# Token trunk: spatial gating, HGRN recurrence, forgetting attention and convolutional feed-forward

A Trainium2 kernel in Tile, and a series of changes to it. Each change is traced through the code, then its result is given.

The kernel runs a stack of layers over 256 tokens of width 2048: `mixer_ab` with spatial gating and a gated recurrence, `mixer_c` with attention under forget gates, and `ffn` with short convolutions. Weights stream in by DMA and most are split into F32R high and low halves, and TensorE sums three partial products into PSUM banks. VectorE, ScalarE and GpSimd do the normalisation, gating and softmax work between the matmuls. Side work is written as Python generators that `tick()` advances one step at a time, so the yields fix where each piece stands in the code. Tile orders reads against writes and hands out slots per tag, and `tc.add_manual_dep` adds ordering edges on top.

## The inputs

The reference program's inputs, by name, type and shape:

~~~text
x: float32 [1, 256, 2048]
mix_norm: float32 [2, 2048]
ab_w_in: float32 [1, 2048, 6144]
ab_sp_w: float32 [1, 8, 128, 128]
ab_sp_b: float32 [1, 8, 128]
ab_v_norm: float32 [1, 1024]
hgrn_gamma: float32 [3, 1024]
hgrn_o_norm: float32 [1, 128]
ab_w_out: float32 [1, 2048, 2048]
c_w_in: float32 [1, 2048, 8208]
c_b_f: float32 [1, 16]
c_q_norm: float32 [1, 128]
c_k_norm: float32 [1, 128]
c_w_out: float32 [1, 2048, 2048]
ffn_norm: float32 [2, 2048]
ffn_w_up: float32 [2, 2048, 11264]
ffn_conv_w: float32 [2, 3, 11264]
ffn_conv_b: float32 [2, 11264]
ffn_w_down: float32 [2, 5632, 2048]
~~~

## The kernel

This version passes the check below. Parts that the changes do not touch are left out, as marked.

~~~python
import math
from contextlib import ExitStack
import concourse.bass as bass
import concourse.tile as tile
from concourse import mybir
from concourse._compat import with_exitstack
F32 = mybir.dt.float32
F32R = mybir.dt.float32r
U16 = mybir.dt.uint16
AF = mybir.ActivationFunctionType
ALU = mybir.AluOpType
AX = mybir.AxisListType
P = 128
S = 256
D = 2048
KT = D // P
NH = 8
CH = 16
HID = 5632
HT = HID // P
STEPS = ((3, 1), (3, 1), (3, 2), (2, 0))
BLK = 32
LAG = 6
FORGET = 4
PAIR = 5
WAIT = 4
PACE = 4
EPS = 1e-6
WARM = 8
FETCH = {0: (0, 1), 1: (1, 1), 2: (2, 2), 4: (4, 2), 6: (6, 2), 8: (8, 2), 10: (10, 2), 12: (12, 2), 14: (14, 2)}
LANE = 64
SMALL = 4
LEVELS = (64, 32, 16, 8, 4, 2, 1)
NL = len(LEVELS)
MCOLS = 2 * (NL + 1) * P
C_MIX, C_FFN, C_GAM = 0, 32, 64
C_ON, C_VN, C_QN, C_KN, C_BF = 88, 89, 97, 98, 99
C_CW = 100
C_CB = C_CW + 2 * 3 * 2 * HT
NPP = C_CB + 2 * 2 * HT
K_ID, K_TRI, K_CM, K_REV = 0, 128, 256, 384
NK = K_REV + P
LNEXP = "natural_log_exp_and_others"
TABLE = {AF.Ln: LNEXP, AF.Exp: LNEXP, AF.Sigmoid: "sigmoid_and_others",
         AF.Gelu: "gelu_and_others", AF.Silu: "silu_and_others"}
@with_exitstack
def tile_trunk(ctx: ExitStack, tc: tile.TileContext, x, pp_d, cst_d, mlev_d, msk_d,
               w_v, w_f, w_g, w_i, w_q, w_u, w_abo, w_cf, w_cqkv, w_cg, w_co, w_up, w_dn, spw_d, spb_d, out):
    nc = tc.nc
    V, SC, PE = nc.vector, nc.scalar, nc.tensor
    cp = ctx.enter_context(tc.tile_pool(name="cp", bufs=1))
    wp = ctx.enter_context(tc.tile_pool(name="wp", bufs=4))
    apool = ctx.enter_context(tc.tile_pool(name="ap", bufs=KT))
    tp = ctx.enter_context(tc.tile_pool(name="tp", bufs=2))
    pm = ctx.enter_context(tc.tile_pool(name="pm", bufs=4, space=bass.MemoryType.PSUM))
    count = [0]
    def nm(base):
        count[0] += 1
        return f"{base}_{count[0]}"
    xT = []
    xload = []
    for c0, n in ((0, 1), (1, 1), (2, 2), (4, 2), (6, 2), (8, 4), (12, 4)):
        t = cp.tile([P, n, S], F32, tag=f"x{c0}", name=f"x{c0}")
# ... lines 64 to 66 left out
    pp = cp.tile([P, -(-NPP // LANE) * LANE], F32, tag="pp", name="pp")
    cst = cp.tile([P, K_REV], F32, tag="cst", name="cst")
    ones = cp.tile([P, P], F32, tag="ones", name="ones")
    one1 = cp.tile([P, LANE], F32, tag="one1", name="one1")[:, 0:1]
# ... lines 71 to 76 left out
    def act(out_, in_, func, **kw):
        name = TABLE.get(func)
        if name is not None and name != epoch["set"]:
            ld = SC.preload_act_table_set(name)
            for o in epoch["ops"]:
                tc.add_manual_dep(ld.ins, o.ins.name, order, reason="table order")
            epoch.update(set=name, load=ld, ops=[ld])
        r = SC.activation(out_, in_, func, **kw)
        if name is not None:
            tc.add_manual_dep(r.ins, epoch["load"].ins.name, order, reason="table order")
            epoch["ops"].append(r)
        return r
    def view(ap, off, *dims):
        return bass.AP(ap.tensor, ap.offset + off, [list(ap.ap[0])] + [list(d) for d in dims])
    def back(ap):
        return view(ap, P - 1, (-1, P))
    def turned(ap):
        return view(ap, 0, (1, 2), (2, P))
    def in_turn2(ap):
        return view(ap, 0, (1, P), (P, 2))
    def bank():
        return psum["pool"].tile([P, 512], F32, tag="px", name=nm("px"), bufs=psum["banks"])
    def banks(stack, n):
        psum.update(pool=stack.enter_context(tc.tile_pool(name=nm("px"), bufs=1, space=bass.MemoryType.PSUM)), banks=n)
        return psum["pool"]
# ... lines 102 to 104 left out
    def tick():
        steps[0] += 1
        while queue and len(flight) < depth[0]:
            flight.append(queue.pop(0))
        for g in list(flight):
            if next(g, flight) is flight:
                flight.remove(g)
    depth = [2]
    def start(g):
        if next(g, g) is not g:
            flight.append(g)
    warm = pm.tile([P, 512], F32, tag="pm", name="warm")
    for i in range(WARM):
        PE.matmul(warm[:, 0:P], ones, ones, start=True, stop=True)
    def drain():
        while flight or queue:
            tick()
    deep = {"pool": None, "turn": 0, "dma": None}
    def in_turn(r):
        if deep["dma"] is not None:
            tc.add_manual_dep(r.ins, deep["dma"].ins.name, order, reason="queue order")
        deep["dma"] = r
    def fetch_x(k):
        if k in FETCH:
            c0, n = FETCH[k]
            t, i, _ = part[c0]
            in_turn(nc.sync.dma_start(t[:, i:i + n], x[:, c0:c0 + n, :]))
    def three(n):
# ... lines 133 to 139 left out
        w = wpool.tile([P, n], F32, tag="w", name=nm("w"), bufs=nw)
        wh = pool.tile([P, n], F32R, tag="wh", name=nm("wh"), bufs=ns)
        wl = pool.tile([P, n], F32R, tag="wl", name=nm("wl"), bufs=ns)
        return w, wh, wl
    def halves(w, wh, wl):
        r = deep["wh"] = SC.activation(wh, w, AF.Copy)
        deep["wl"] = V.tensor_tensor(wl, w, wh.bitcast(F32), ALU.subtract)
        return r
    before = {}
    def in_order(what, r):
        if what in before:
            tc.add_manual_dep(r.ins, before[what].ins.name, order, reason="piece order")
        before[what] = r
    def weights(src, n, rows=None):
        w, wh, wl = three(n)
        in_order("w", nc.sync.dma_start(w if rows is None else w.rearrange("p (m c) -> p m c", m=rows), src))
        halves(w, wh, wl)
        for what in ("wh", "wl"):
            in_order(what, deep[what])
        return wh, wl
    def by_two(t, i):
        return view(t, i * 512, (1, 256), (256, 2))
    def to_two(ps):
        return view(ps, 0, (2, 256), (1, 2))
    def to_rows(ps):
        return view(ps, 0, (256, 2), (2, P), (1, 2))
    def cols2(ap):
        return ap.rearrange("p (b c) -> p b c", b=2)
    def cols4(ap):
        return ap.rearrange("p (a b c) -> p a b c", a=2, b=2)
    def of_two(ps):
        return view(ps, 0, (1, 2), (2, 256))
    def of_rows(ps):
        return view(ps, 0, (1, 2), (256, 2), (2, P))
    def by_rows(t, i):
        return view(t, i * P, (2 * P, 2), (1, P), (4 * P, 2))
    def project_first(wsrc, norm, then):
        ps = [[pm.tile([P, 512], F32, tag="pm", name=nm("pm")) for _ in range(2)] for _ in range(2)]
        def piece(k, c, g, wh, wl, ks, T):
            for i in ks:
                a = norm.a[k + i]
                for j, (o, t) in enumerate(((0, wh), (0, wl), (S, wh))):
                    PE.matmul(to_two(ps[g][T]), a[:, o + T * P:o + (T + 1) * P], by_two(t, i),
                              start=k + i + j == 0, stop=k + i == KT - 1 and j == 2)
# ... lines 184 to 234 left out
    def project(wsrc, acts, chunks=(8, 8), k0=0, run=2, parts=None):
        ps = pm.tile([P, 512], F32, tag="pm", name=nm("pm"))
# ... lines 237 to 252 left out
    def project_tok(wsrc, norm, room=None):
        ps = [pm.tile([P, 512], F32, tag="pm", name=nm("pm")) for _ in range(2)]
# ... lines 255 to 273 left out
    def project_four(w4, acts, n, k0=0, ks=None, ps=None, more=False):
        begun = ps is not None
        ps = ps or [pm.tile([P, 512], F32, tag="pm", name=nm("pm")) for _ in range(2)]
# ... lines 277 to 290 left out
        return ps
    def transposed(src, tmp, dst, queues=(nc.sync, nc.gpsimd)):
        blocks(src, tmp)
        moves(tmp, dst, queues)
    def blocks(src, tmp):
        for T in range(2):
            V.transpose(tmp.rearrange("p (b m i t) -> p b m i t", b=4, m=4, t=2)[:, :, :, :, T],
                        src(T).rearrange("p (m b j) -> p b m j", m=4, b=4))
    def moves(tmp, dst, queues=(nc.sync, nc.gpsimd), rows=range(4)):
        n = 2 * BLK
        for a in rows:
            for b in range(4):
                queues[(a + b) % len(queues)].dma_start(dst[BLK * b:BLK * (b + 1), :, a * n:(a + 1) * n],
                                  tmp[BLK * a:BLK * (a + 1), b * 4 * n:(b + 1) * 4 * n]
                                  .rearrange("p (m r) -> p m r", m=4))
    def split(dst, src, gain=None, eng=SC, turn=False):
        if turn:
            h, lo = (dst[:, i * S:(i + 1) * S].rearrange("p (t n) -> p t n", t=2) for i in range(2))
# ... lines 309 to 324 left out
    def held(r, last="wh"):
        tc.add_manual_dep(r.ins, deep[last].ins.name, order, reason="not before")
    def split_pairs(dst, src, gain=None):
        src = view(src, 0, (2, 2), (1, 2), (4, P // 2))
        h, lo = (dst[:, i * S:(i + 1) * S].rearrange("p (t u n) -> p t u n", t=2, u=2) for i in range(2))
        r = SC.activation(h, src, AF.Copy, scale=1.0 if gain is None else gain)
        if gain is None:
            V.tensor_tensor(lo, src, h.bitcast(F32), ALU.subtract)
        else:
            for t in range(2):
                V.scalar_tensor_tensor(lo[:, t], src[:, t], gain, h[:, t].bitcast(F32), ALU.mult, ALU.subtract)
        return r
    def rsq(dst, src, n):
        tag = "sq" if dst.shape[-1] == S else "rm"
        cols = dst.shape[-1] if dst.shape[-1] == S else LANE // math.prod(dst.shape[1:-1])
        m, t = (tp.tile(list(dst.shape[:-1]) + [max(cols, dst.shape[-1])], F32, tag=tag, name=nm(n_))
                [..., 0:dst.shape[-1]] for n_ in ("rm", "rt"))
        V.tensor_scalar(m, src, 1.0 / n, EPS, ALU.mult, ALU.add)
        act(dst, m, AF.Ln)
        act(dst, dst, AF.Exp, scale=-0.5)
        V.scalar_tensor_tensor(t, dst, -0.5, dst, ALU.mult, ALU.mult)
        V.tensor_tensor(t, t, m, ALU.mult)
        V.scalar_tensor_tensor(dst, t, 1.5, dst, ALU.add, ALU.mult)
    def sumsq(dst, src, sq):
        V.tensor_tensor(sq, src, src, ALU.mult)
        V.tensor_reduce(dst, sq.rearrange("p (h d) -> p h d", d=P), AX.X, ALU.add)
    class Norm:
        def __init__(self, col, turn=False):
            self.col = col
            self.turn = turn
            self.Rt = None
            self.a = [None] * KT
            self.acc = cp.tile([P, S], F32, tag="acc", name=nm("acc"), bufs=2)
            self.n = 0
        def feed_split(self, k, eng=SC):
            a = apool.tile([P, 512], F32R, tag="a", name=nm("a"), bufs=KT)
            split(a, xT[k], pp[:, self.col + k:self.col + k + 1], eng, self.turn)
            self.a[k] = a
        def feed_square(self, k, eng=None):
            if self.n == 0:
                r = SC.activation(self.acc, xT[k], AF.Square)
            else:
                sq = tp.tile([P, S], F32, tag="sq", name=nm("sq"))
                r = SC.activation(sq, xT[k], AF.Square)
            if "mm" not in deep:
                tc.add_manual_dep(r.ins, deep["hold"].ins.name, order, reason="not before")
            if self.n:
                (eng or V).tensor_tensor(self.acc, self.acc, sq, ALU.add)
            self.n += 1
        def feed(self, k):
            self.feed_split(k)
            self.feed_square(k)
        def finish_tok(self):
            p2 = bank()
            for T in range(2):
                lhs = self.acc[:, T * P:(T + 1) * P] if not self.turn else view(self.acc, T, (2, P))
                r = PE.matmul(p2[:, 2 * T:2 * T + 2], lhs, ones[:, 0:2], start=True, stop=True)
                if "mm" in deep:
                    tc.add_manual_dep(r.ins, deep["mm"].ins.name, order, reason="not before")
            Rt = cp.tile([P, LANE], F32, tag="Rt", name=nm("Rt"), bufs=2)[:, 0:2]
# ... lines 385 to 387 left out
            self.Rt = Rt
    def add_four(q, ps, z, tmp, dst, nxt, halves=1, queues=(nc.sync, nc.gpsimd)):
        for T in range(2):
            SC.activation(cols4(z[:, T]), of_rows(ps[T]), AF.Copy)
# ... lines 392 to 410 left out
    def mixer_ab(norm):
        es = ExitStack()
        hp = es.enter_context(tc.tile_pool(name="hp", bufs=1))
        px = banks(es, 2)
        def quad(n):
            return hp.tile([P, 512], F32R, tag="two", name=nm(n), bufs=2 * NH)
        def keep(n):
            return hp.tile([P, S], F32, tag="mg" if n == "mg" else "lf", name=nm(n), bufs=NH)
        gv = []
        def finish():
            for k in range(KT):
                norm.feed_square(k)
                if k % 2:
                    yield
            for _ in norm.finish_tok():
                pass
        for g, ps in enumerate(project_first(w_v, norm, lambda: queue.append(finish()))):
            v = hp.tile([P, 2, 512], F32, tag="tok", name=nm("gv"), bufs=2)
# ... lines 429 to 436 left out
        A = norm.a
        def fetch_late(*args, behind="wh"):
            r = SC.dma_start(*args)
            tc.add_manual_dep(r.ins, deep[behind].ins.name, order, reason="queue order")
        fetch_late(cst, cst_d[:, 0:K_REV], behind="hold")
        fetch_late(pp[:, C_FFN:C_CW], pp_d[:, C_FFN:C_CW], behind="hold")
        def wide(n):
            return hp.tile([P, 1024], F32, tag="QK", name=nm(n), bufs=2)
# ... lines 445 to 448 left out
        msk = hp.tile([P, NL * P], U16, tag="msk", name="msk")
        kst = hp.tile([P, NL - 1, 2, P], F32, tag="E", name="kst", bufs=2).rearrange("p a b c -> p (a b c)")[:, 0:NL * P]
        fetch_late(kst, msk_d)
        near, tri = kst[:, (NL - 1) * P:NL * P], cst[:, K_TRI:K_TRI + P]
        two = hp.tile([P, 2, P], F32, tag="pairs", name="pairs")
        def tables():
            held(V.tensor_copy(msk, kst), "wl")
            nc.gpsimd.tensor_tensor(two[:, 0], near, tri, ALU.mult)
            nc.gpsimd.tensor_tensor(two[:, 1], near, two[:, 0], ALU.subtract)
            nc.gpsimd.tensor_tensor(two, two, ident.unsqueeze(1).to_broadcast([P, 2, P]), ALU.add)
        mg = [keep("mg") for _ in range(NH)]
        def tied(r):
            tc.add_manual_dep(r.ins, deep["last"].ins.name, order, reason="not before")
            return r
        def mix(h, ps):
            for c in range(2):
                d0 = (h % 4) * P
                tied(PE.matmul(ps[:, c * P:(c + 1) * P], gv[h // 4][:, c, d0:d0 + P], wt[0][:, h],
                               start=True, stop=True))
            yield
            V.scalar_tensor_tensor(mg[h].rearrange("p (c t) -> p c t", c=2),
                                   ps[:, 0:S].rearrange("p (c t) -> p c t", c=2),
                                   pp[:, C_VN + h:C_VN + h + 1],
                                   wt[1][:, h].unsqueeze(1).to_broadcast([P, 2, P]),
                                   ALU.mult, ALU.add)
        ss = hp.tile([P, LANE], F32, tag="ss", name="ss")
        def mixes():
            def sums(g, T):
                i = (2 * g + T) * 4
                j = hp.tile([P, 512], F32, tag="junk", name=nm("junk"), bufs=1)
                held(V.tensor_tensor(j, gv[g][:, T], gv[g][:, T], ALU.mult), "wl")
                V.tensor_reduce(ss[:, i:i + 4], j.rearrange("p (h d) -> p h d", d=P), AX.X, ALU.add)
            halves_ = [(g, T) for g in (1, 0) for T in range(2)]
            for i, (g, T) in enumerate(halves_):
                yield
                held(act(cols2(gv[g][:, T]), of_two(last[T]) if g else cols2(gv[0][:, T]), AF.Gelu,
# ... lines 485 to 493 left out
            for g in range(2):
                yield
                for T in range(2):
                    i = (2 * g + T) * 4
                    v4 = gv[g][:, T].rearrange("p (h d) -> p h d", d=P)
                    held(V.tensor_tensor(v4, v4, ss[:, i:i + 4].unsqueeze(2).to_broadcast([P, 4, P]),
                                         ALU.mult), "wl")
            yield
            held(V.tensor_tensor(wt[0], wt[0], tri.unsqueeze(1).to_broadcast([P, NH, P]), ALU.mult), "wl")
            yield
            yield
            for h in range(0, NH, 2):
                ps = bank()
                both = [mix(h + i, ps[:, i * S:(i + 1) * S]) for i in range(2)]
                for m in both:
# ... lines 509 to 513 left out
        gm = hp.tile([P, LANE], F32, tag="gm", name="gm")
# ... lines 515 to 518 left out
        def bound():
            V.tensor_tensor(mx, g3[0], g3[1], ALU.max)
            V.tensor_tensor(mx, mx, g3[2], ALU.max)
            for i in range(3):
                V.tensor_tensor(e3[i], g3[i], mx, ALU.subtract)
            act(ge, ge, AF.Exp)
            V.tensor_tensor(omlb, e3[1], e3[2], ALU.add)
            V.tensor_tensor(sm_, omlb, e3[0], ALU.add)
            V.reciprocal(sm_, sm_)
            V.tensor_tensor(omlb, omlb, sm_, ALU.mult)
# ... lines 529 to 532 left out
        def gates(j, z):
            for _ in range(LAG):
                yield
            for i in range(4):
                l = keep("lf")
                t = hp.tile([P, 4, P], F32, tag="two", name=nm("kq"), bufs=2 * NH)
# ... lines 539 to 546 left out
        for j in range(2):
            ps = project_four(w_f[4 * j:4 * j + 4], A, KT)
            z, tmp = (hp.tile([P, 1024], F32, tag="E", name=nm(n), bufs=2) for n in ("zf", "tmp"))
            for T in range(2):
                SC.activation(cols4(z[:, T * 512:(T + 1) * 512]), of_rows(ps[T]), AF.Copy, scale=Rt[:, T:T + 1])
            t = hp.tile([P, 1024], F32, tag="o", name=nm("turn"), bufs=2)
# ... lines 553 to 555 left out
        depth[0] = 5
        itoks, left, os_ = [], [NH], []
        sos = hp.tile([P, LANE], F32, tag="so", name="sos")[:, 0:2 * NH].rearrange("p (j t h) -> p j t h", j=2, t=2)
        H = P // 2
        sts = [hp.tile([P, 2, P], F32, tag=f"st{i}", name=f"st{i}") for i in range(4)]
        for st in sts:
            V.memset(st, 0.0)
        within = [px.tile([P, n], F32, tag=f"lv{i}", name=f"lv{i}") for i, n in enumerate((512, 512))]
        for w in within:
            V.memset(w, 0.0)
        first = [0]
        def hgrn(h):
            l, t = lf[h], kq[h]
            d0 = (h % 4) * P
            while steps[0] < first[0]:
                yield
            first[0] = steps[0] + PACE
            yield
            held(SC.activation(l, l, AF.Identity, bias=lb[:, h:h + 1], scale=omlb[:, h:h + 1]))
            st = sts[h % 4]
            kd = hp.tile([P, 2, P], F32, tag="kd", name=nm("kd"), bufs=1)
            later, kb = view(l, 1, (P - 1, 2), (2, H)), view(kd, 1, (P - 1, 2), (2, H))
            held(V.reciprocal(kb, later), "wl")
            SC.activation(view(kd, 0, (P + 1, 2), (2, H)), view(t, 0, (3 * P + 1, 2), (2, H)), AF.Copy)
            nc.gpsimd.tensor_tensor(kb, kb, view(t, 1, (3 * P - 1, 2), (2, H)), ALU.mult)
            qs = view(t, 2 * P + 1, (-P - 1, 2), (2, H))
            nc.gpsimd.tensor_tensor(qs, qs, later, ALU.mult)
            tots = hp.tile([P, S], F32, tag="tot", name=nm("tot"), bufs=2)
            tot = {1: l}
            for n in reversed(LEVELS[1:]):
                m = P // n
                tot[2 * n] = tots[:, S - 2 * m:S - m]
                nc.gpsimd.tensor_tensor(tot[2 * n], view(tot[n], 0, (2, m)), view(tot[n], 1, (2, m)), ALU.mult)
            yield
            dg = within[1][:, P:3 * P].rearrange("p (a b) -> p a b", a=2)
            for T in range(2):
                for r in range(0, P, BLK):
                    tied(PE.matmul(dg[r:r + BLK, T, r:r + BLK], kd[:, T, r:r + BLK], t[:, 2 - T, r:r + BLK],
                                   start=True, stop=True))
            V.tensor_tensor(st, dg, two, ALU.mult)
            yield
            qs = view(t, 2 * P, (1 - P, 2), (2, H))
            V.tensor_tensor(qs, qs, view(l, 0, (P + 1, 2), (2, H)), ALU.mult)
            E = hp.tile([P, NL - 1, 2, P], F32, tag="E", name=nm("E"), bufs=2)
            for li in reversed(range(NL)):
                n = LEVELS[li]
                m = P // n
                for sl in range(2 if n > 1 else 0):
                    to = P + n if sl else 3 * P + n
                    SC.activation(E[:, li, sl].rearrange("p (b two n) -> p b two n", two=2, n=n),
                                  view(t, P * sl, (2 * n, 64 // n), (to, 2), (1, n)), AF.Copy)
                if li:
                    both = view(t, 0, (2 * P + n, 2), (2 * n, P // n), (1, n))
                    V.tensor_tensor(both, both, view(tot[n], 1, (-1, 2), (2, m), (0, n)), ALU.mult)
                else:
                    even = view(t, 0, (P, 2), (1, n))
                    V.tensor_tensor(even, even, view(tot[n], 1, (m, 2), (0, n)), ALU.mult)
                if n in (4, 16):
                    yield
            for _ in range(5):
                yield
            xps = bank()
            tied(PE.matmul(xps[:, 0:P], t[:, 0], t[:, 1], start=True, stop=True))
            places = [(xps, P)] + [(within[0], i * P) for i in range(4)] + [(within[1], 0)]
            for li in reversed(range(NL - 1)):
                for r in range(0, P, BLK):
                    o, n = (H - r // H * H, H) if li == 0 else (r ^ BLK if li == 1 else r, BLK)
                    d, c = places[li]
                    c += o if li else 0
                    deep["last"] = tied(PE.matmul(d[r:r + BLK, c:c + n], E[:, li, 0, r:r + BLK], E[:, li, 1, o:o + n],
                                                  start=True, stop=True))
            s128 = hp.tile([P, P], F32, tag="s128", name=nm("s128"), bufs=3)
            SC.activation(back(s128), xps[:, 0:P], AF.Copy)
            for r in (0, H):
                SC.activation(st[r:r + H, r // H, H - r:P - r], xps[r:r + H, P:P + H], AF.Copy)
            for li in (1, *reversed(range(2, NL - 1))):
                n = LEVELS[li]
                d, c = places[li]
                sv = view(st[:, 1], 0, (2 * n, 64 // n), (n - P, 2), (1, n))
                V.copy_predicated(sv, *(t_.rearrange("p (b two n) -> p b two n", two=2, n=n)
                                        for t_ in (msk[:, li * P:(li + 1) * P], d[:, c:c + P])))
            s1 = hp.tile([P, P], F32, tag="s1", name=nm("s1"), bufs=2)
            SC.activation(back(s1), st[:, 1], AF.Copy)
            for _ in range(5 + (h < NH - 1)):
                yield
            while len(itoks) <= h // 4 or steps[0] < itoks[h // 4][1] + 1:
                yield
            itok = itoks[h // 4][0]
            op = bank()
            i0, i1 = (itok[:, T, d0:d0 + P] for T in range(2))
            tied(PE.matmul(op[:, 0:P], st[:, 0], i0, start=True, stop=True))
            tied(PE.matmul(op[:, P:S], s128, i0, start=True, stop=False))
            tied(PE.matmul(op[:, P:S], s1, i1, start=False, stop=True))
            o = os_[h // 4]
            SC.activation(o[:, :, d0:d0 + P], op[:, 0:S].rearrange("p (t d) -> p t d", t=2), AF.Copy)
            so = sos[:, h // 4]
            ot = op[:, S:S + P]
            for T in range(2):
                SC.activation(ot, o[:, T, d0:d0 + P], AF.Square, scale=Rt[:, T:T + 1],
                              accum_out=so[:, T, h % 4:h % 4 + 1])
            if h % 4 == 3:
                yield
                rsq(so, so, P)
                V.tensor_tensor(so, so, Rt.unsqueeze(2).to_broadcast([P, 2, 4]), ALU.mult)
                for T in range(2):
                    o4 = o[:, T].rearrange("p (h d) -> p h d", d=P)
                    held(V.tensor_tensor(o4, o4, so[:, T].unsqueeze(2).to_broadcast([P, 4, P]), ALU.mult), "wl")
            left[0] -= 1
        gz = []
        def flip(itok, late):
            tmp, rows = (hp.tile([P, 512], F32, tag="ar", name=nm(n), bufs=3) for n in ("tmp", "rows"))
            V.transpose(tmp, late)
            V.transpose(rows.rearrange("p (c j) -> p c j", j=BLK), view(tmp, BLK - 1, (BLK, P // 8), (-1, BLK)))
            yield
            for b in range(4):
                nc.gpsimd.dma_start(itok[BLK * b:BLK * (b + 1), 1], rows[BLK * (3 - b):BLK * (4 - b)])
            yield
            itoks.append((itok, steps[0]))
        def values(j):
            ps = project_tok(w_i[j], norm)
            itok = hp.tile([P, 2, 512], F32, tag="tok", name=nm("itok"), bufs=2)
            late = hp.tile([P, 512], F32, tag="ar", name=nm("late"), bufs=3)
            SC.activation(cols2(late), of_two(ps[1]), AF.Copy, scale=Rt[:, 1:2])
            SC.activation(cols2(itok[:, 0]), of_two(ps[0]), AF.Copy, scale=Rt[:, 0:1])
            start(flip(itok, late))
        silu = []
        def gated(j):
            while left[0] > NH - 4 * (j + 1):
                yield
            z, t = gz[j], os_[j].rearrange("p t c -> p (t c)")
            while len(silu) < j:
                yield
            yield
# ... lines 689 to 693 left out
            tmp = hp.tile([P, 1024], F32, tag="tok", name=nm("tmp"), bufs=2)
# ... lines 695 to 706 left out
        for h in range(NH):
# ... lines 708 to 711 left out
            if h % 4 == 0:
                os_.append(hp.tile([P, 2, 512], F32, tag="o", name=nm("o"), bufs=2))
# ... lines 714 to 724 left out
        def spatial(j, z):
            for _ in range(LAG):
                yield
            for i in range(4):
                b = 4 * j + i
                u = keep("zu")
                held(act(u.rearrange("p (t n) -> p t n", t=2), view(z, i * S, (1, 2), (2, P)), AF.Gelu))
                V.tensor_tensor(u, u, mg[b], ALU.mult)
                yB[b] = quad("ya")
                split(yB[b], u, turn=True)
                yield
        for j in range(2):
            ps = project_four(w_u[4 * j:4 * j + 4], A, KT)
            z, tmp = (hp.tile([P, 1024], F32, tag="E", name=nm(n), bufs=2) for n in ("zu", "tmp"))
            for T in range(2):
                SC.activation(cols4(z[:, T * 512:(T + 1) * 512]), of_rows(ps[T]), AF.Copy, scale=Rt[:, T:T + 1])
            t = hp.tile([P, 1024], F32, tag="tok", name=nm("turn"), bufs=2)
# ... lines 742 to 745 left out
        def product(k):
            n = (k + 8) % KT
            while yB[n] is None:
                tick()
            return yB[n]
        def stretch(q, ks, **kw):
            return project_four(w_abo[4 * q:4 * q + 4], product, KT, ks=ks, **kw)
        ahead = None
        for q in range(4):
# ... lines 755 to 762 left out
            z = hp.tile([P, 2, 512], F32, tag="tok", name=nm("zo"), bufs=2)
            tmp = hp.tile([P, 1024], F32, tag="E", name=nm("tmp"), bufs=2)
# ... lines 765 to 771 left out
    def mixer_c(norm):
        es = ExitStack()
        hp = es.enter_context(tc.tile_pool(name="cpool", bufs=1))
        dp = es.enter_context(tc.tile_pool(name="dp", bufs=1, space=bass.MemoryType.DRAM))
        deep.update(pool=es.enter_context(tc.tile_pool(name="cw", bufs=1)), turn=0, more=1)
        A = norm.a
        w2 = hp.tile([P, KT, CH], F32, tag="w2", name="w2")
        def fetch():
            for _ in range(FORGET):
                yield
            w = hp.tile([P, D], F32, tag="big", name="w_cf", bufs=1)
            nc.sync.dma_start(w, w_cf)
            for _ in range(LAG):
                yield
            held(V.tensor_tensor(w2, w.rearrange("p (k c) -> p k c", k=KT)[..., 0:CH],
                                 pp[:, norm.col:norm.col + KT].unsqueeze(2).to_broadcast([P, KT, CH]), ALU.mult), "wl")
# ... lines 788 to 794 left out
        gq = hp.tile([P, LANE], F32, tag="gq", name="gq")[:, 0:1]
        V.tensor_scalar(gq, pp[:, C_QN:C_QN + 1], pp[:, C_KN:C_KN + 1], float(P) ** -0.5, ALU.mult, ALU.mult)
        ct = hp.tile([P, 2, 2 * CH], F32, tag="ct", name="ct")[..., 0:CH]
        cb = hp.tile([P, D], F32, tag="big", name="cb", bufs=1).rearrange("p (h s) -> p h s", s=S)
        def forget():
            ps = pm.tile([P, 512], F32, tag="pm", name=nm("pm"))
            pr = bank()
            for g in range(4):
                PE.matmul(pr[BLK * g:BLK * (g + 1), 0:LANE], ones[:, 0:BLK], norm.acc[:, LANE * g:LANE * (g + 1)],
                          start=True, stop=True)
            for k in range(KT):
                r = k % 4 * BLK
                PE.matmul(ps[r:r + CH, 0:S], w2[:, k], xT[k], start=k < 4, stop=k >= KT - 4, skip_group_check=True)
            return ps, pr
        def sums(ps, pr):
            yield
            yield
            Rq = hp.tile([P, LANE], F32, tag="Rq", name="Rq")
            full = [hp.tile([P, 6, P], F32, tag="pt", name=nm("rows"), bufs=2).rearrange("p m q -> p (m q)")
# ... lines 814 to 818 left out
            R = rows[1][:, 2 * S:3 * S]
# ... lines 820 to 833 left out
            V.tensor_tensor(f, f, R, ALU.mult)
            V.tensor_scalar(f, f, pp[0:CH, C_BF:C_BF + 1], None, ALU.add)
            yield
            held(SC.activation(fa, f, AF.Abs))
            act(fa, fa, AF.Exp, scale=-1.0)
            act(fa, fa, AF.Ln, bias=one1[0:CH])
            V.scalar_tensor_tensor(f, f, 0.0, fa, ALU.min, ALU.subtract)
            V.tensor_tensor_scan(fc[0:CH], on, f, 0.0, ALU.mult, ALU.add)
            cd.insert(0, dp.tile([CH, S], F32, tag="cd", name="cd"))
            nc.gpsimd.dma_start(cd[0], fc[0:CH, :])
            spread(0)
        def spread(g):
            c = 4 * (g % 2)
            nc.gpsimd.dma_start(cb[:, c:c + 4], cd[0][4 * g:4 * g + 4].partition_broadcast(P))
        def columns(fc):
            ps = bank()
            for T in range(2):
                PE.transpose(ps[:, T * P:(T + 1) * P], fc[:, T * P:(T + 1) * P], ident)
            V.tensor_copy(ct, ps[:, 0:S].rearrange("p (t c) -> p t c", t=2)[..., 0:CH])
        left, soft = [CH], [CH]
        rsum = hp.tile([P, LANE], F32, tag="rs", name="rs")
        os_, rss = [], []
        turn = [0]
        def attend(hs, q, k, v, o, rs, mark, more):
            while len(mark) < 2 or steps[0] < max(turn[0], mark[1] + LAG + 2):
                yield
            turn[0] = steps[0] + PAIR
            qks = []
            for h in hs:
                tq, tk = q[:, h % 4], k[:, h % 4]
                k0 = hp.tile([P, P], F32, tag="k0", name=nm("k0"), bufs=2)
                kk = hp.tile([P, 2, S], F32R, tag="kk", name=nm("kk"), bufs=2)
                qq = hp.tile([P, 2, P], F32R, tag="qq", name=nm("qq"), bufs=2)
                q1 = view(tq, 1, (2, P))
                kh, kl = (kk[:, j].rearrange("p (t n) -> p t n", t=2) for j in range(2))
                held(SC.activation(k0, view(tk, 0, (2, P)), AF.Copy, scale=gq))
                held(SC.activation(kh, turned(tk), AF.Copy, scale=gq))
                held(SC.activation(qq[:, 0], q1, AF.Copy))
                held(V.scalar_tensor_tensor(kl, turned(tk), gq, kh.bitcast(F32), ALU.mult, ALU.subtract), "wl")
                held(V.tensor_tensor(qq[:, 1], q1, qq[:, 0].bitcast(F32), ALU.subtract), "wl")
                qks.append((view(tq, 0, (2, P)), k0, qq, kk))
            yield
            sc = hp.tile([P, 6, P], F32, tag="sc", name=nm("sc"), bufs=1)
            scf = sc.rearrange("p a b -> p (a b)")
            sps = [bank() for _ in qks]
            for sp, (q0, k0, qq, kk) in zip(sps, qks):
                PE.matmul(sp[:, 0:P], q0, k0, start=True, stop=True)
            for sp, (q0, k0, qq, kk) in zip(sps, qks):
                for a, b in ((0, 0), (0, 1), (1, 0)):
                    PE.matmul(sp[:, P:3 * P], qq[:, a], in_turn2(kk[:, b]), start=a + b == 0, stop=a == 1)
            sums = []
            for i, (h, sp) in enumerate(zip(hs, sps)):
                c0 = 3 * P * i
                parts = ((c0, c0 + P), (c0 + P, c0 + 3 * P))
                V.scalar_tensor_tensor(scf[:, c0:c0 + P], sp[:, 0:P], ct[:, 0, h:h + 1], cb[:, h % 8, 0:P],
                                       ALU.add, ALU.subtract)
                V.scalar_tensor_tensor(scf[:, c0 + P:c0 + 3 * P].rearrange("p (t n) -> p t n", t=2), turned(sp[:, P:3 * P]),
                                       ct[:, 1, h:h + 1], cb[:, h % 8].rearrange("p (t n) -> p t n", t=2),
                                       ALU.add, ALU.subtract)
                V.tensor_tensor(sc[:, 3 * i:3 * i + 3:2], sc[:, 3 * i:3 * i + 3:2],
                                cst[:, K_CM:K_CM + P].unsqueeze(1).to_broadcast([P, 2, P]), ALU.add)
                mxs = hp.tile([P, LANE], F32, tag="mxs", name=nm("mxs"), bufs=2)[:, 0:2]
                sms = rs[:, :, h % 4:h % 4 + 1]
                for T, (a, b) in enumerate(parts):
                    V.tensor_reduce(mxs[:, T:T + 1], scf[:, a:b], AX.X, ALU.max, negate=True)
                for T, (a, b) in enumerate(parts):
                    act(scf[:, a:b], scf[:, a:b], AF.Exp, bias=mxs[:, T:T + 1], accum_out=sms[:, T])
                sums.append(sms)
                soft[0] -= 1
            yield
            yield
            tmp = hp.tile([P, 6 * P], F32, tag="ptmp", name=nm("ptmp"), bufs=2)
            for i, sms in enumerate(sums):
                t = V.transpose(tmp.rearrange("p (b m i) -> p b m i", b=4, m=6)[:, :, 3 * i:3 * i + 3],
                                sc[:, 3 * i:3 * i + 3].rearrange("p m (b j) -> p b m j", b=4))
# ... lines 909 to 912 left out
            pt = hp.tile([P, 6, P], F32, tag="pt", name=nm("pt"), bufs=2)
            for a in range(4):
                for b in range(4):
                    nc.gpsimd.dma_start(pt[BLK * b:BLK * (b + 1), :, BLK * a:BLK * (a + 1)],
                                        tmp[BLK * a:BLK * (a + 1), b * n:(b + 1) * n]
                                        .rearrange("p (m r) -> p m r", m=6))
# ... lines 919 to 922 left out
            pair = [hp.tile([P, 2, S], F32R, tag=n, name=nm(n), bufs=1) for n in ("ph", "pl")]
            near = pt.rearrange("p (i m) q -> p i (m q)", i=2)[:, :, 0:S]
            held(SC.activation(pair[0], near, AF.Copy))
            held(V.tensor_tensor(pair[1], near, pair[0].bitcast(F32), ALU.subtract), "wl")
            yield
            vs, v1 = v
            ops = [bank() for _ in hs]
            for a, b in ((0, 0), (2, 2), (0, 1), (1, 0)):
                for i, h in enumerate(hs):
                    d0 = (h % 4) * P
                    if a == 2:
                        PE.matmul(view(ops[i], 1, (2, P)), v1[:, d0:d0 + P], pt[:, 3 * i + 2], start=False, stop=False,
                                  skip_group_check=True)
                    else:
                        PE.matmul(ops[i][:, 0:S], vs[a][:, d0:d0 + P], in_turn2(pair[b][:, i]), start=a + b == 0, stop=a == 1,
                                  skip_group_check=True)
            for op, h in zip(ops, hs):
                SC.activation(o[:, h % 4], op[:, 0:S], AF.Copy)
                left[0] -= 1
        def piece(tag, bufs):
            return hp.tile([P, 1024], F32, tag=tag, name=nm(tag), bufs=bufs).rearrange("p (t c) -> p t c", t=2)
        def flat(t):
            return t.rearrange("p t c -> p (t c)")
        def heads(t):
            return flat(t).rearrange("p (m t) -> p m t", m=4)
        def turn_rows(ps, ss, j, dst, mark):
# ... lines 949 to 956 left out
            for T in range(2):
                z4 = z[:, T].rearrange("p (h d) -> p h d", d=P)
                V.tensor_tensor(z4, z4, ss[:, j, T].unsqueeze(2).to_broadcast([P, 4, P]), ALU.mult)
            yield
            transposed(lambda T: z[:, T], tmp, dst)
            mark.append(steps[0])
        for g in range(CH // 4):
            qkv, mark = [], []
            ss = hp.tile([P, 2, 2, LANE // 4], F32, tag="ss", name=nm("ss"), bufs=2)[..., 0:4]
            for j in range(3):
# ... lines 967 to 972 left out
                if j == 2:
                    vs = [hp.tile([P, 512], F32R, tag=n, name=nm(n), bufs=2) for n in ("vh", "vl")]
                    v1 = hp.tile([P, 512], F32, tag="v", name=nm("v"), bufs=2)
                    SC.activation(cols2(vs[0]), of_two(ps[0]), AF.Copy, scale=Rt[:, 0:1])
                    SC.activation(cols2(v1), of_two(ps[1]), AF.Copy, scale=Rt[:, 1:2])
                    V.scalar_tensor_tensor(cols2(vs[1]), of_two(ps[0]), Rt[:, 0:1], cols2(vs[0]).bitcast(F32),
                                           ALU.mult, ALU.subtract)
                    qkv.append((vs, v1))
                    break
                t = piece("turn", 4)
# ... lines 983 to 991 left out
        def gate(q, z):
# ... lines 993 to 1010 left out
            for i in range(4):
                if not room:
                    tag, n, of = places.pop(0)
                    w = hp.tile([P, n * 512], F32R, tag=tag, name=nm("yc"), bufs=of)
# ... lines 1015 to 1025 left out
        def product(k):
            while yB[k] is None:
                tick()
            return yB[k]
        def stretch(q, ks, **kw):
            return project_four(w_co[4 * q:4 * q + 4], product, KT, ks=ks, **kw)
# ... lines 1032 to 1047 left out
    def ffn(l, norm, last):
        es = ExitStack()
        hp = es.enter_context(tc.tile_pool(name="fp", bufs=1))
        deep.update(pool=es.enter_context(tc.tile_pool(name="fw", bufs=1)), turn=0, more=2)
        A = norm.a
        depth[0] = 4
        nxt = None if last else Norm(C_MIX + KT)
        def room():
            return (hp.tile([P, 1024], F32, tag="tmp", name=nm("tmp"), bufs=1),
                    hp.tile([P, 4, S], F32, tag="zt", name=nm("zt"), bufs=2))
        def four(j0):
            ps = project_four(w_up[l, j0:j0 + 4], A, KT)
            tmp, zt = room()
            def empty():
                while norm.Rt is None:
                    yield
                z = [hp.tile([P, 512], F32, tag="z", name=nm("z"), bufs=2) for _ in range(2)]
                for T in range(2):
                    SC.activation(cols4(z[T]), of_rows(ps[T]), AF.Copy, scale=norm.Rt[:, T:T + 1])
                transposed(lambda T: z[T], tmp, zt)
                for _ in range(LAG):
                    yield
            return zt, empty()
        def conv(z, j, half):
            def w(i):
                c = C_CW + (l * 3 + i) * 2 * HT + j
                return pp[:, c:c + 1]
            cb = C_CB + l * 2 * HT + j
            c = hp.tile([P, S], F32, tag="conv", name=nm("conv"), bufs=6)
            held(SC.activation(c, z, AF.Identity, bias=pp[:, cb:cb + 1], scale=w(2)))
            V.scalar_tensor_tensor(c[:, 1:], z[:, :S - 1], w(1), c[:, 1:], ALU.mult, ALU.add)
            V.scalar_tensor_tensor(c[:, 2:], z[:, :S - 2], w(0), c[:, 2:], ALU.mult, ALU.add)
            return c
        def up(j0):
            za, ea = four(j0)
            ca = []
            def gate():
                yield from ea
                for i in range(4):
                    a = conv(za[:, i], j0 + i, 0)
                    act(a, a, AF.Silu)
                    ca.append(a)
                    yield
            start(gate())
            zb, eb = four(HT + j0)
            def fill():
                yield from eb
                for i in range(4):
                    b = conv(zb[:, i], HT + j0 + i, 1)
                    V.tensor_tensor(b, b, ca[i], ALU.mult)
                    t = hp.tile([P, 512], F32R, tag="hid", name=nm("hid"), bufs=20)
                    split(t, b, turn=True)
                    hid.append(t)
                    yield
            start(fill())
        y = hp.tile([P, 2, D], F32, tag="y", name=nm("y"))
# ... lines 1104 to 1123 left out
        def finish_x(m):
            if last:
                t, i, end = part[m]
                if m >= KT - 4:
                    nc.sync.dma_start(out[:, m, :], xT[m])
                elif m == end:
                    nc.sync.dma_start(out[:, m - i:m + 1, :], t)
            else:
                nxt.feed(m)
# ... lines 1133 to 1196 left out
def kernel(**inputs):
# ... lines 1198 to 1202 left out
    def cols(v):
        return np.ascontiguousarray(v.reshape(-1, P).T)
    def blocks(w, n=P):
        k, m = w.shape
        return np.ascontiguousarray(
            w.reshape(k // P, P, m // n, n).transpose(2, 1, 0, 3)).reshape(m // n, P, k // P * n)
# ... lines 1209 to 1216 left out
    def ab(part):
        c = "uvqfig".index(part) * (D // 2)
        return a["ab_w_in"][0][:, c:c + D // 2]
# ... lines 1220 to 1237 left out
    for name, v in arrays.items():
        v = np.ascontiguousarray(v)
        feed[f"in_{name}"] = v
        args.append(nc.dram_tensor(f"in_{name}", v.shape, F32, kind="ExternalInput").ap())
    args.append(nc.dram_tensor("out", (P, KT, S), F32, kind="ExternalOutput").ap())
# ... lines 1243 to 1247 left out
~~~

## The check

Each version is built for the chip and then run in the instruction-level simulator with its race detector on. The run must end, and the outputs must be finite and agree with the reference within bounds. A version can fail by a data race (a PSUM bank conflict among them), a semaphore race, a deadlock, NaN or inf, wrong values, a read of memory that it has not written, or a refusal by the build. The simulator fills memory that was never written with NaN and refuses most reads of bytes that still belong to an earlier tile. Tile gives a tile its slot at its first write; tiles of one tag take their slots in the order in which the code first writes them, while other ready work may be reordered; a deadlock over slots is found when the kernel is built.

## Change 1, to the kernel above

~~~diff
--- before.py
+++ after.py
@@ -887,8 +887,7 @@
                 parts = ((c0, c0 + P), (c0 + P, c0 + 3 * P))
                 V.scalar_tensor_tensor(scf[:, c0:c0 + P], sp[:, 0:P], ct[:, 0, h:h + 1], cb[:, h % 8, 0:P],
                                        ALU.add, ALU.subtract)
-                V.scalar_tensor_tensor(scf[:, c0 + P:c0 + 3 * P].rearrange("p (t n) -> p t n", t=2), turned(sp[:, P:3 * P]),
-                                       ct[:, 1, h:h + 1], cb[:, h % 8].rearrange("p (t n) -> p t n", t=2),
+                V.scalar_tensor_tensor(scf[:, c0 + P:c0 + 3 * P], sp[:, P:3 * P], ct[:, 1, h:h + 1], cb[:, h % 8],
                                        ALU.add, ALU.subtract)
                 V.tensor_tensor(sc[:, 3 * i:3 * i + 3:2], sc[:, 3 * i:3 * i + 3:2],
                                 cst[:, K_CM:K_CM + P].unsqueeze(1).to_broadcast([P, 2, P]), ALU.add)
@@ -931,13 +930,13 @@
                 for i, h in enumerate(hs):
                     d0 = (h % 4) * P
                     if a == 2:
-                        PE.matmul(view(ops[i], 1, (2, P)), v1[:, d0:d0 + P], pt[:, 3 * i + 2], start=False, stop=False,
+                        PE.matmul(ops[i][:, P:S], v1[:, d0:d0 + P], pt[:, 3 * i + 2], start=False, stop=False,
                                   skip_group_check=True)
                     else:
-                        PE.matmul(ops[i][:, 0:S], vs[a][:, d0:d0 + P], in_turn2(pair[b][:, i]), start=a + b == 0, stop=a == 1,
+                        PE.matmul(ops[i][:, 0:S], vs[a][:, d0:d0 + P], pair[b][:, i], start=a + b == 0, stop=a == 1,
                                   skip_group_check=True)
             for op, h in zip(ops, hs):
-                SC.activation(o[:, h % 4], op[:, 0:S], AF.Copy)
+                SC.activation(turned(o[:, h % 4]), op[:, 0:S].rearrange("p (t n) -> p t n", t=2), AF.Copy)
                 left[0] -= 1
         def piece(tag, bufs):
             return hp.tile([P, 1024], F32, tag=tag, name=nm(tag), bufs=bufs).rearrange("p (t c) -> p t c", t=2)
~~~

The change reads `sp[:, P:3 * P]` and `cb[:, h % 8]` flat in the score addition, feeds `pair[b][:, i]` flat to the value matmuls, and moves the interleave to the write of `o`. Two things are to be checked: whether `sp[:, P:3 * P]` holds its columns in the block order of `cb` and `scf`, and whether `ops[i]` and `turned(o[:, h % 4])` place each query at its own position.

`kh` and `kl` are filled from `turned(tk)`, so column `t * P + n` of `kk` is key `t * P + n`. The score matmuls still take `in_turn2(kk[:, b])`, whose dims `(1, P), (P, 2)` send that key to column `2 * n + t` of `sp[:, P:3 * P]`. `cb[:, h % 8]` is in block order, since its entries `0:P` serve the keys of `k0`. The flat addition therefore sets `sp` column 1, which is key 128, beside `cb` entry 1. Only columns 0 and 255 agree. Slice `3 * i + 2` of `sc` now holds keys 64–127 and 192–255, so the `K_CM` mask hides the wrong keys, and the weights later meet rows of `v` that belong to other keys.

`pair[b][:, i]` holds queries 0–127 and then 128–255, so `ops[i]` is in block order and `ops[i][:, P:S]` adds to queries 128–255. `turned(o[:, h % 4])` puts column `t * P + n` at `2 * n + t`, which is the layout of `o`. This place holds, but every head attends wrongly for queries 128–255.

Verdict: it gives wrong values.

Result: the version gave wrong values.

~~~text
output 0 (1, 256, 2048): relative error 9.355e-02 (under 2e-2 is asked for); farthest at (0, 136, 1383): -9.016005516052246 for -3.514413356781006
~~~

## Change 2, to the kernel above

~~~diff
--- before.py
+++ after.py
@@ -587,6 +587,7 @@
                 tot[2 * n] = tots[:, S - 2 * m:S - m]
                 nc.gpsimd.tensor_tensor(tot[2 * n], view(tot[n], 0, (2, m)), view(tot[n], 1, (2, m)), ALU.mult)
             yield
+            yield
             dg = within[1][:, P:3 * P].rearrange("p (a b) -> p a b", a=2)
             for T in range(2):
                 for r in range(0, P, BLK):
@@ -612,7 +613,7 @@
                     V.tensor_tensor(even, even, view(tot[n], 1, (m, 2), (0, n)), ALU.mult)
                 if n in (4, 16):
                     yield
-            for _ in range(5):
+            for _ in range(4):
                 yield
             xps = bank()
             tied(PE.matmul(xps[:, 0:P], t[:, 0], t[:, 1], start=True, stop=True))
@@ -638,7 +639,7 @@
             SC.activation(back(s1), st[:, 1], AF.Copy)
             for _ in range(5 + (h < NH - 1)):
                 yield
-            while len(itoks) <= h // 4 or steps[0] < itoks[h // 4][1] + 1:
+            while len(itoks) <= h // 4 or steps[0] < itoks[h // 4][1] + 2:
                 yield
             itok = itoks[h // 4][0]
             op = bank()
~~~

The change adds a yield before the `dg` matmuls in `hgrn`, removes one before `xps`, and makes the wait on `itoks` one step longer. Two things are to be checked: whether the `dg` matmuls read `kd` before the next head takes its single slot, and whether the slots of `s1`, `s128` and the `px` banks can be released in the order later heads first write them.

A head that sets `first[0] = steps[0] + PACE` at step s writes `kd` at s + 1, and two yields later its eight `dg` matmuls stand at s + 3. The next head sets `first[0]` at s + 4 or later and writes `kd` at s + 5 or later. The readers of the single slot precede that write and need nothing from it.

Up to `xps` the yields are 1 + 2 + 1 + 2 + 4 = 10, as with 1 + 1 + 1 + 2 + 5. `s128` and `s1` are written at s + 10 and `op` reads them at s + 16, or s + 15 for the last head. `s1`, with two slots, is next needed at s + 18 or later, and `s128`, with three, at s + 22 or later. In `hgrn` each `px` bank is read out in the step that fills it.

Where `itoks` holds `op` longer, an `xps` waiting for an `s128` slot keeps one bank and the other serves `op`. There `op` moves one step, and the overwrite of `st` four heads later also moves one step, so the kernel's order of the two stands.

Verdict: it passes the check.

Result: the version passed the check.

## Change 3, on top of change 2

~~~diff
--- before.py
+++ after.py
@@ -613,7 +613,7 @@
                     V.tensor_tensor(even, even, view(tot[n], 1, (m, 2), (0, n)), ALU.mult)
                 if n in (4, 16):
                     yield
-            for _ in range(4):
+            for _ in range(5):
                 yield
             xps = bank()
             tied(PE.matmul(xps[:, 0:P], t[:, 0], t[:, 1], start=True, stop=True))
~~~

The change restores the fifth yield in `hgrn` between the level products and `xps`, so everything from `xps` onward moves one step later, up to an `op` that `itoks` holds. Two things are to be checked: whether the two slots of `E` and of `s1` can be released before later heads need them, and whether `st` is read by the `op` matmuls before the head that reuses `sts[h % 4]` overwrites it.

Let s be the step at which a head sets `first[0]`. `E` is first written at s + 4. The yields to `xps` are now 1 + 2 + 1 + 2 + 5 = 11, so the level matmuls read `E` at s + 11. Heads are `PACE` = 4 steps apart or more, so the second head after it first writes its `E` at s + 12 or later, behind those reads. `s1` is written at s + 11 and read by `op` at s + 17, while the second head after it writes its own at s + 19 or later. `E` is released by code that stands ahead of the next claim, and so is `s1` unless `itoks` holds `op`. A held `op` keeps its step while each `xps` comes one step later, so no further claim on `s1`, `s128` or `px` gets ahead of it. `s128` has three slots and is next needed at s + 23 or later.

`sts[h % 4]` returns four heads later. That head sets `first[0]` at s + 16 or later and runs `V.tensor_tensor(st, dg, two, ALU.mult)` at s + 19 or later, after the `op` matmuls at s + 17. Where the `itoks` test decides instead, the step of `op` does not depend on the added yield, and the overwrite does not move either.

Verdict: it passes the check.

Result: the version passed the check.

## Change 4, on top of change 3

~~~diff
--- before.py
+++ after.py
@@ -450,12 +450,14 @@
         kst = hp.tile([P, NL - 1, 2, P], F32, tag="E", name="kst", bufs=2).rearrange("p a b c -> p (a b c)")[:, 0:NL * P]
         fetch_late(kst, msk_d)
         near, tri = kst[:, (NL - 1) * P:NL * P], cst[:, K_TRI:K_TRI + P]
-        two = hp.tile([P, 2, P], F32, tag="pairs", name="pairs")
+        two = hp.tile([P, 2, P], U16, tag="pairs", name="pairs")
         def tables():
             held(V.tensor_copy(msk, kst), "wl")
-            nc.gpsimd.tensor_tensor(two[:, 0], near, tri, ALU.mult)
-            nc.gpsimd.tensor_tensor(two[:, 1], near, two[:, 0], ALU.subtract)
-            nc.gpsimd.tensor_tensor(two, two, ident.unsqueeze(1).to_broadcast([P, 2, P]), ALU.add)
+            both = hp.tile([P, 2, P], F32, tag="kd", name="both", bufs=1)
+            nc.gpsimd.tensor_tensor(both[:, 0], near, tri, ALU.mult)
+            nc.gpsimd.tensor_tensor(both[:, 1], near, both[:, 0], ALU.subtract)
+            nc.gpsimd.tensor_tensor(both, both, ident.unsqueeze(1).to_broadcast([P, 2, P]), ALU.add)
+            V.tensor_copy(two, both)
         mg = [keep("mg") for _ in range(NH)]
         def tied(r):
             tc.add_manual_dep(r.ins, deep["last"].ins.name, order, reason="not before")
@@ -587,13 +589,12 @@
                 tot[2 * n] = tots[:, S - 2 * m:S - m]
                 nc.gpsimd.tensor_tensor(tot[2 * n], view(tot[n], 0, (2, m)), view(tot[n], 1, (2, m)), ALU.mult)
             yield
-            yield
-            dg = within[1][:, P:3 * P].rearrange("p (a b) -> p a b", a=2)
+            dg = bank()[:, 0:S].rearrange("p (a b) -> p a b", a=2)
             for T in range(2):
                 for r in range(0, P, BLK):
                     tied(PE.matmul(dg[r:r + BLK, T, r:r + BLK], kd[:, T, r:r + BLK], t[:, 2 - T, r:r + BLK],
                                    start=True, stop=True))
-            V.tensor_tensor(st, dg, two, ALU.mult)
+            V.copy_predicated(st, two, dg)
             yield
             qs = view(t, 2 * P, (1 - P, 2), (2, H))
             V.tensor_tensor(qs, qs, view(l, 0, (P + 1, 2), (2, H)), ALU.mult)
@@ -629,7 +630,7 @@
             SC.activation(back(s128), xps[:, 0:P], AF.Copy)
             for r in (0, H):
                 SC.activation(st[r:r + H, r // H, H - r:P - r], xps[r:r + H, P:P + H], AF.Copy)
-            for li in (1, *reversed(range(2, NL - 1))):
+            for li in reversed(range(1, NL - 1)):
                 n = LEVELS[li]
                 d, c = places[li]
                 sv = view(st[:, 1], 0, (2 * n, 64 // n), (n - P, 2), (1, n))
~~~

The change makes `two` a U16 mask built through a `kd` tile, puts `dg` in a `bank()` tile merged by `copy_predicated`, drops one yield, and reorders the level copies. Two things are to be checked: whether entries of `st` outside `two` hold right values when `sts[h % 4]` is reused, and whether every `dg` element that `copy_predicated` reads has been written.

`V.memset(st, 0.0)` clears each of the four `st` tiles once. After that a head writes them through `two`, through the fixed half-block copies from `xps`, and through the level masks in `msk`. These positions are the same for every head, so a reused tile has each of them rewritten and the others still zero. This place holds.

`dg` is now `bank()[:, 0:S]`, a tile from the two `px` slots that `mix`, `xps` and `op` also use. Eight matmuls write it, each 32 partitions by 32 columns at `dg[r:r + BLK, T, r:r + BLK]`. A partition thus receives 2 × 32 = 64 of its 256 columns. In the version it starts from, `dg` lay in `within[1]`, which `V.memset(w, 0.0)` had filled. No such write precedes here.

`V.copy_predicated(st, two, dg)` takes all 256 columns of `dg` as data, whatever `two` selects. The other 192 columns still belong to an earlier tile of that slot, so the read is refused.

Verdict: it reads memory that it has not written, or goes out of bounds.

Result: the version read memory that it had not written, or went out of bounds.

~~~text
RuntimeError: Attempt to read data for psum tensor px_196_1139 (id: 20) accessed memory that's potentially conflicting with
  - px_156_869 (line 98, id: 13)
~~~

## Change 5, on top of change 2

~~~diff
--- before.py
+++ after.py
@@ -639,7 +639,7 @@
             SC.activation(back(s1), st[:, 1], AF.Copy)
             for _ in range(5 + (h < NH - 1)):
                 yield
-            while len(itoks) <= h // 4 or steps[0] < itoks[h // 4][1] + 2:
+            while len(itoks) <= h // 4 or steps[0] < itoks[h // 4][1] + 1:
                 yield
             itok = itoks[h // 4][0]
             op = bank()
~~~

The change shortens the wait on `itoks` in `hgrn` by one step, keeping the added yield before `dg` and the four yields before `xps`. Two things are to be checked: whether the `op` matmuls read `itok` only after the transfers in `flip` have filled it, and whether the `px` banks taken for `op` and `xps` are first written in an order that lets each slot be released.

`values` fills `itok[:, 0]` by `SC.activation` before it starts `flip`. `flip` issues its four `nc.gpsimd.dma_start` calls into `itok[:, 1]` in one step, yields, and only then runs `itoks.append((itok, steps[0]))`. A head spins while `len(itoks) <= h // 4`, so its `op` matmuls stand in the code after all five writes. Tile tracks those writes and makes the matmuls wait for each transfer to complete. The number added to `itoks[h // 4][1]` only chooses the step at which the reads are written.

With s the step that sets `first[0]`, `xps` is taken at s + 10 and `op` at s + 16, or s + 15 for the last head, unless `itoks` holds it. `xps` is read into `s128` and `st` in its own step, and `op` into `o` in its own, so neither bank is held across a yield. The two heads that follow take `xps` at s + 14 and s + 18 or later. A shorter hold can move `op` only earlier, so `s1`, `s128` and `st` are freed no later for the heads that reuse them.

Verdict: it passes the check.

Result: the version passed the check.

## Change 6, to the kernel above

~~~diff
--- before.py
+++ after.py
@@ -880,7 +880,7 @@
                 PE.matmul(sp[:, 0:P], q0, k0, start=True, stop=True)
             for sp, (q0, k0, qq, kk) in zip(sps, qks):
                 for a, b in ((0, 0), (0, 1), (1, 0)):
-                    PE.matmul(sp[:, P:3 * P], qq[:, a], in_turn2(kk[:, b]), start=a + b == 0, stop=a == 1)
+                    PE.matmul(sp[:, P:3 * P], qq[:, a], kk[:, b], start=a + b == 0, stop=a == 1)
             sums = []
             for i, (h, sp) in enumerate(zip(hs, sps)):
                 c0 = 3 * P * i
~~~

The change feeds `kk[:, b]` to the three score matmuls without `in_turn2`, and leaves the addition that reads `turned(sp[:, P:3 * P])` as it was. Two things are to be checked: whether `turned` reads `sp[:, P:3 * P]` in the column order that the matmuls write, and whether each score then meets the `cb[:, h % 8]` entry of its own key.

`kh` and `kl` are written from `turned(tk)`, so `kk[:, b]` holds key `t * P + n` at column `t * P + n`. Fed flat, it makes column c of `sp[:, P:3 * P]` the score of key c. The addition still reads `turned(sp[:, P:3 * P])`, with dims `(1, 2), (2, P)`, whose element `[t, n]` is column `2 * n + t`. The matmuls write block order and the read assumes interleaved order, so element `[t, n]` is the score of key `2 * n + t`.

`cb[:, h % 8].rearrange("p (t n) -> p t n", t=2)` gives element `[t, n]` the entry of key `t * P + n`. At t = 1, n = 0 the score of key 1 meets the entry of key 128, and the two keys agree only at 0 and 255. Slice `3 * i + 2` of `sc` then holds the odd keys, so the `K_CM` mask falls on the wrong keys, and the value matmuls weight row n of `vs` by the score of key `2 * n`. Queries 0–127 use `sp[:, 0:P]` and escape; queries 128–255 come out wrong.

Verdict: it gives wrong values.

Result: the version gave wrong values.

~~~text
output 0 (1, 256, 2048): relative error 9.366e-02 (under 2e-2 is asked for); farthest at (0, 202, 528): 11.119421005249023 for 5.777233600616455
~~~
